# A change to a kernel

A Trainium2 kernel in Tile. Each change is traced through the code before it is run; then its result is given, and at the end why.

## The inputs

From the reference program:

~~~python
D_MODEL = 2048
BATCH = 1
SEQ = 256
DEPTH = 1
HEAD_DIM = 128
N_ATTN_HEADS = 8
ATTN_W = N_ATTN_HEADS * HEAD_DIM
DILATED_PATTERNS = ((128, 1), (512, 4), (2048, 16))
BAND_BLOCK = 128
N_GLA_HEADS = 4
GLA_DK = 128
GLA_DV = 256
GLA_KW = N_GLA_HEADS * GLA_DK
GLA_VW = N_GLA_HEADS * GLA_DV
GLA_GATE_RANK = 16
GLA_TAU = 16.0
GLA_CHUNK = 64
MIX_COLS = 3 * ATTN_W + 2 * GLA_KW + 2 * GLA_VW + GLA_GATE_RANK
N_MEM = 256
N_XATTN_HEADS = 4
XATTN_W = N_XATTN_HEADS * HEAD_DIM
D_FF = 5632
ROPE_THETA = 10000.0
EPS = 1e-6
NEG = -1e30
kernel_name = "hybrid_dilated_gla_macaron_layer"
_drawn_inputs = setup_inputs
def setup_inputs(seed: int = 0) -> dict:
    key = jax.random.key(seed)
    ks = iter(jax.random.split(key, 32))
    L = DEPTH
    def w(shape, fan_in):
        return jax.random.normal(next(ks), shape, jnp.float32) * (fan_in ** -0.5)
    def gain(shape):
        return 1.0 + 0.02 * jax.random.normal(next(ks), shape, jnp.float32)
    return {
        "x": jax.random.normal(next(ks), (BATCH, SEQ, D_MODEL), jnp.float32),
        "mem": jax.random.normal(next(ks), (BATCH, N_MEM, D_MODEL), jnp.float32),
        "ffn1_norm": gain((L, D_MODEL)),
        "ffn1_w_gate": w((L, D_MODEL, D_FF), D_MODEL),
        "ffn1_w_up": w((L, D_MODEL, D_FF), D_MODEL),
        "ffn1_w_down": w((L, D_FF, D_MODEL), D_FF),
        "mix_norm": gain((L, D_MODEL)),
        "w_in": w((L, D_MODEL, MIX_COLS), D_MODEL),
        "attn_q_norm": gain((L, HEAD_DIM)),
        "attn_k_norm": gain((L, HEAD_DIM)),
        "gla_w_gate2": w((L, GLA_GATE_RANK, GLA_KW), GLA_GATE_RANK),
        "gla_b_gate2": 0.01 * jax.random.normal(next(ks), (L, GLA_KW), jnp.float32),
        "gla_out_norm": gain((L, GLA_DV)),
        "w_out": w((L, ATTN_W + GLA_VW, D_MODEL), ATTN_W + GLA_VW),
        "xattn_norm": gain((L, D_MODEL)),
        "mem_norm": gain((L, D_MODEL)),
        "xattn_w_q": w((L, D_MODEL, XATTN_W), D_MODEL),
        "xattn_w_k": w((L, D_MODEL, XATTN_W), D_MODEL),
        "xattn_w_v": w((L, D_MODEL, XATTN_W), D_MODEL),
        "xattn_q_norm": gain((L, HEAD_DIM)),
        "xattn_k_norm": gain((L, HEAD_DIM)),
        "xattn_w_o": w((L, XATTN_W, D_MODEL), XATTN_W),
        "ffn2_norm": gain((L, D_MODEL)),
        "ffn2_w_gate": w((L, D_MODEL, D_FF), D_MODEL),
        "ffn2_w_up": w((L, D_MODEL, D_FF), D_MODEL),
        "ffn2_w_down": w((L, D_FF, D_MODEL), D_FF),
    }
def setup_inputs(seed=0):
    import zlib
    import numpy as np
    out = dict(_drawn_inputs(seed))
    spreads = {}
    factors = {'ffn1_norm': 5.372,
     'mix_norm': 3.38,
     'attn_q_norm': 8.0,
     'attn_k_norm': 8.0,
     'gla_b_gate2': 8.0,
     'gla_out_norm': 7.755,
     'xattn_norm': 8.0,
     'mem_norm': 8.0,
     'xattn_q_norm': 8.0,
     'xattn_k_norm': 8.0,
     'ffn2_norm': 7.815}
    for name, (base, spread) in spreads.items():
        noise = np.random.default_rng([zlib.crc32(name.encode()), seed]).standard_normal(out[name].shape)
        drawn = base * np.exp(spread * noise) if base else spread * noise
        out[name] = __import__('jax').numpy.asarray(drawn.astype(out[name].dtype))
    for name, factor in factors.items():
        out[name] = (out[name] * factor).astype(out[name].dtype)
    return out
~~~

## The kernel

This version passes the check below.

~~~python
from contextlib import ExitStack
import concourse.bass as bass
import concourse.tile as tile
from concourse import mybir
from concourse.masks import make_identity
from concourse._compat import with_exitstack
F32 = mybir.dt.float32
F32R = mybir.dt.float32r
U32 = mybir.dt.uint32
AF = mybir.ActivationFunctionType
ALU = mybir.AluOpType
AX = mybir.AxisListType
PSUM = bass.MemoryType.PSUM
P = 128
S = 256
TT = S // P
D = 2048
NC = D // 512
FF = 5632
NF = FF // 512
EPS = 1e-6
NEG = 1e30
HD = 128
CH = 64
WPRI = 200
WARM = 10
WB = 4
PR0 = 10
PR1 = 9
ATT = 4
XK = 7
MEML = 3
SCD = 1
SCI = 1
ROPE = 8
XPRI = 170
MEM0 = 2
MEMS = 3
UB = 34
SB = 6
FRAW = 3
FWB = 3
PARTS = ((0, 1, 2, 3), (4, 5, 6, 7), (8, 9, 10))
@with_exitstack
def layer_kernel(ctx: ExitStack, tc: tile.TileContext, A: dict, out: bass.AP):
    nc = tc.nc
    V, SC, G, PE, SY = nc.vector, nc.scalar, nc.gpsimd, nc.tensor, nc.sync
    con = ctx.enter_context(tc.tile_pool(name="con", bufs=1))
    wp = ctx.enter_context(tc.tile_pool(name="wp", bufs=3))
    sp = ctx.enter_context(tc.tile_pool(name="sp", bufs=SB))
    st = ctx.enter_context(tc.tile_pool(name="st", bufs=16))
    pa = ctx.enter_context(tc.tile_pool(name="pa", bufs=4, space=PSUM))
    pm = ctx.enter_context(tc.tile_pool(name="pm", bufs=4, space=PSUM))
    phase = {}
    def open_phase(name, half_step):
        phase.update(half_step=half_step, loads=0,
                     pool=tc.alloc_tile_pool(name=name, bufs=1, reuse_waits="tile"))
    def close_phase():
        phase["pool"].release()
    def U(shape, dt, name):
        return phase["pool"].tile(shape, dt, tag="u", name=name, bufs=UB)
    def FT(tag, bufs, shape, dt, name):
        return phase["pool"].tile(shape, dt, tag=tag, name=name, bufs=bufs)
    def W2(shape, name, dt=F32):
        return sp.tile(shape, dt, tag="w", name=name)
    def ST(n, name):
        return st.tile([P, n], F32, tag="st", name=name)
    def PM(shape, name):
        return pm.tile(shape, F32, tag="ps", name=name)
    pend = []
    def later(n, fn):
        pend.append([n, fn])
    def tick():
        due = []
        for e in pend:
            e[0] -= 1
            if e[0] <= 0:
                due.append(e)
        for e in due:
            pend.remove(e)
            e[1]()
    gain = con.tile([P, 82], F32, name="gain")
    xload, wload = [], []
    open_phase("half1", True)
    with tc.high_priority(100000):
        SY.dma_start(gain, A["gains"])
        for g in range(3):
            raw = wp.tile([P, 4, 512], F32, tag="raw", name="raw")
            wload.append(raw)
            step = 2 if g else 1
            xr = FT("h", 8, [P, 4, S], F32, "xr")
            xload.append(xr)
            for k in range(0, 4, step):
                SY.dma_start(xr[:, k:k + step], A["xT"][g, :, k:k + step])
                SY.dma_start(raw[:, k:k + step], A["ffn1_w_gate"][0, g, :, k:k + step])
    xs = [con.tile([P, TT, 512], F32, name=f"x{c}") for c in range(NC)]
    def load(W, c, g):
        if wload:
            return wload.pop(0)
        kn, n = W.shape[-2:]
        with tc.high_priority(WPRI):
            phase["loads"] += 1
            if phase["half_step"] and phase["loads"] % 2:
                raw = FT("raw", FRAW, [P, kn, n], F32, "raw")
            else:
                raw = wp.tile([P, kn, n], F32, tag="raw", name="raw")
            SY.dma_start(raw, W[c, g])
        return raw
    def split(wh, wl, src):
        SC.copy(wh, src)
        V.tensor_sub(wl, src, wh.bitcast(F32))
    def wgroup(W, c, g, fine=None):
        raw = load(W, c, g)
        n = W.shape[-1]
        kn = W.shape[-2]
        whole = phase["half_step"]
        m = kn if whole else kn // 2
        for h in range(1 if whole else 2):
            with tc.high_priority(WPRI):
                wh, wl = (FT(x, FWB if whole else WB, [P, m, n], F32R, x) for x in ("wh", "wl"))
                for i in range(m if fine else 1):
                    d = slice(i, i + 1) if fine else slice(0, m)
                    if fine:
                        fine(m * h + i)
                    split(wh[:, d], wl[:, d], raw[:, m * h + d.start:m * h + d.stop])
            ks = [(kn * g + m * h + kk, wh[:, kk], wl[:, kk]) for kk in range(m)]
            for i in range(0, m, kn // 2):
                yield ks[i:i + kn // 2]
    def mm3(acc, lhs, half, first, last, ts=range(TT), seeded=False):
        for t in ts:
            for i, (k, wh, wl) in enumerate(half):
                lh, ll = lhs(k, t)
                PE.matmul(acc[t], lh, wh, start=first and i == 0, stop=False, skip_group_check=seeded)
                PE.matmul(acc[t], lh, wl, start=False, stop=False, skip_group_check=seeded)
                PE.matmul(acc[t], ll, wh, start=False, stop=last and i == len(half) - 1, skip_group_check=seeded)
    def sums_of(ga, gb, put):
        (ah, al), (bh, bl) = ga, gb
        fa, fb = (FT("h", 8, [P, 4, S], F32, n) for n in ("fa", "fb"))
        V.tensor_add(fa, ah.bitcast(F32), al.bitcast(F32))
        V.tensor_add(fb, bh.bitcast(F32), bl.bitcast(F32))
        t0, t1 = slice(0, P), slice(P, S)
        sa, sb = (FT("h", 8, [P, 2, 4, P], F32, n) for n in ("sa", "sb"))
        V.tensor_sub(sa[:, 0], fa[:, :, t1], fb[:, :, t1])
        V.tensor_sub(sa[:, 1], sa[:, 0], fa[:, :, t0])
        V.tensor_sub(sb[:, 0], fa[:, :, t0], fa[:, :, t1])
        V.tensor_add(sb[:, 1], fb[:, :, t0], sa[:, 1])
        for i, x in enumerate((sa, sb)):
            split(*put(i), x)
    def product(acc, lhs, w, start):
        wh, wl = w
        first = start
        for i, j, w in ((0, 0, wh), (1, 0, wh), (0, 1, wl)):
            for k in range(4):
                PE.matmul(acc, lhs(k)[i], w[:, k], start=first, stop=j == 1 and k == 3, skip_group_check=not start)
                first = False
        tick()
    def strassen(Wl, cl, Wr, cr, lhs, ab, sums, groups):
        a, b = ab
        ral, rar = load(Wl, cl, a), load(Wr, cr, a)
        rbr, rbl = load(Wr, cr, b), load(Wl, cl, b)
        def parts(src):
            with tc.high_priority(WPRI):
                wh, wl = (FT(x, FWB, [P, 4, 512], F32R, x) for x in ("wh", "wl"))
                split(wh, wl, src)
            return wh, wl
        def add(dst, x, y):
            with tc.high_priority(WPRI):
                V.tensor_add(dst, x, y)
        def accumulate(dst, x):
            with tc.high_priority(WPRI):
                G.dma_start(dst, x, accum_op=ALU.add)
        def of(g, t):
            return lambda k: lhs(4 * g + k, t)
        def s_(i):
            return lambda k: tuple(x[:, i, k] for x in sums)
        x, y = PM([P, 512], "x"), PM([P, 512], "y")
        c0l, c0r, c1r = (pa.tile([P, 512], F32, tag="acc", name="acc") for _ in range(3))
        product(x, of(a, 0), parts(ral), True)
        with tc.high_priority(WPRI):
            SC.copy(c0l, x)
        add(ral, ral, rar)
        accumulate(rar, rbr)
        product(y, s_(0), parts(ral), True)
        with tc.high_priority(WPRI):
            ys = W2([P, 512], "ys")
            SC.copy(ys, y)
        add(ral, ral, rbr)
        product(x, s_(1), parts(ral), False)
        with tc.high_priority(WPRI):
            V.tensor_sub(c0r, ys, x)
        product(c0l, of(b, 0), parts(rbl), False)
        accumulate(ral, rbl)
        product(x, s_(2), parts(rar), False)
        with tc.high_priority(WPRI):
            V.tensor_sub(c1r, ys, x)
        product(c0r, s_(3), parts(rbr), False)
        accs = ((c0l, x), (c0r, c1r))
        for i, g in enumerate(groups):
            for acc, W, c in zip(accs, (Wl, Wr), (cl, cr)):
                for h, half in enumerate(wgroup(W, c, g)):
                    mm3(acc, lhs, half, False, i == len(groups) - 1 and h == 1, seeded=True)
                    tick()
                if i == 0 and W is Wl and c == cl:
                    product(x, of(b, 1), parts(ral), False)
        return accs
    def proj(W, c, lhs, groups, fine=None, last=False):
        n = W.shape[-1]
        acc = [pa.tile([P, n], F32, tag="acc", name="acc") for _ in range(TT)]
        groups = list(groups)
        for i, g in enumerate(groups):
            if fine and i:
                fine(4 * i)
            if last and i == len(groups) - 1:
                both = [w for half in wgroup(W, c, g) for w in half]
                for t in range(TT):
                    mm3(acc, lhs, both, i == 0, True, (t,))
                break
            for h, half in enumerate(wgroup(W, c, g, fine if i == 0 else None)):
                mm3(acc, lhs, half, i == 0 and h == 0, i == len(groups) - 1 and h == 1)
                tick()
        return acc
    def split_from_psum(hi, lo, ps):
        SC.copy(hi, ps)
        V.tensor_sub(lo, ps, hi.bitcast(F32))
    xT = {}
    def xtiles(c):
        hi = con.tile([P, 4, S], F32R, name=f"xTh{c}", tag=f"xTh{c}")
        lo = con.tile([P, 4, S], F32R, name=f"xTl{c}", tag=f"xTl{c}")
        xT[c] = (hi, lo)
        return hi, lo
    def packed_load(src, k0, n):
        xr = U([P, n, S], F32, "xr")
        SY.dma_start(xr, src[k0 // 4, :, k0 % 4:k0 % 4 + n])
        return xr
    def packed(xr, k0, n, hi, lo, g0):
        if n == 1:
            SC.activation(xr[:, 0], xr[:, 0], AF.Copy, scale=gain[:, g0 + k0:g0 + k0 + 1])
        else:
            G.tensor_tensor(xr, xr, gain[:, g0 + k0:g0 + k0 + n].unsqueeze(2).broadcast_to([P, n, S]), op=ALU.mult)
        SC.copy(hi, xr)
        V.tensor_sub(lo, xr, hi.bitcast(F32))
    def sumsq(c, src, ss):
        for t in range(TT):
            junk = W2([P, 512], "junk")
            SC.activation(junk, src[:, t], AF.Square, accum_out=ss[:, t, c:c + 1])
    def norm_chunk(c, src, g0, ss):
        sumsq(c, src, ss)
        def turn():
            hi, lo = xtiles(c)
            for t in range(TT):
                tp = PM([P, 4, P], "tp")
                for j in range(4):
                    PE.transpose(tp[:, j], src[:, t, j * P:(j + 1) * P], ident)
                xg = W2([P, 4, P], "xg")
                V.tensor_tensor(xg, tp, gain[:, g0 + 4 * c:g0 + 4 * c + 4].unsqueeze(2).broadcast_to([P, 4, P]),
                                op=ALU.mult)
                sl = slice(t * P, (t + 1) * P)
                SC.copy(hi[:, :, sl], xg)
                V.tensor_sub(lo[:, :, sl], xg, hi[:, :, sl].bitcast(F32))
        later(1, turn)
    def lhs_x(k, t):
        hi, lo = xT[k // 4]
        sl = slice(t * P, (t + 1) * P)
        return hi[:, k % 4, sl], lo[:, k % 4, sl]
    def rpow(dst, src):
        G.tensor_tensor(dst, src, mhalf[:, :src.shape[1]], op=ALU.pow)
    def rstd_of(ss, name):
        tot = ST(TT, name + "t")
        V.tensor_reduce(tot, ss, axis=AX.X, op=ALU.add)
        ms = ST(TT, name + "m")
        V.tensor_scalar(ms, tot, 1.0 / D, EPS, op0=ALU.mult, op1=ALU.add)
        r = con.tile([P, TT], F32, name=name)
        rpow(r, ms)
        return r
    def new_ss(name):
        return con.tile([P, TT, NC], F32, name=name)
    def ffn(pre, r, after, fine=None, last=False):
        wg, wu, wd = (A[f"{pre}_w_{n}"] for n in ("gate", "up", "down"))
        hT = {}
        def turn(f, hs):
            hi, lo = (FT("h", 8, [P, 4, S], F32R, n) for n in ("hTh", "hTl"))
            for t in range(TT):
                tp = PM([P, 4, P], "tp")
                for j in range(4):
                    PE.transpose(tp[:, j], hs[t][:, j * P:(j + 1) * P], ident)
                sl = slice(t * P, (t + 1) * P)
                split_from_psum(hi[:, :, sl], lo[:, :, sl], tp)
            hT[f] = (hi, lo)
        def lhs_h(k, t):
            sl = slice(t * P, (t + 1) * P)
            return tuple(p[:, k % 4, sl] for p in hT[k // 4])
        sums = None
        for part in PARTS:
            for f in part:
                if sums is None:
                    gate = proj(wg, f, lhs_x, range(4), fine)
                    if callable(r):
                        r = r()
                else:
                    gate, upv = strassen(wg, f, wu, f, lhs_x, (0, 1), sums, (2, 3))
                sg = []
                with tc.high_priority(WPRI):
                    for t in range(TT):
                        s = W2([P, 512], "sg")
                        SC.activation(s, gate[t], AF.Silu, scale=r[:, t:t + 1])
                        sg.append(s)
                if sums is None:
                    upv = proj(wu, f, lhs_x, range(4))
                hs = []
                with tc.high_priority(WPRI):
                    for t in range(TT):
                        h = W2([P, 512], "h")
                        V.scalar_tensor_tensor(h, upv[t], r[:, t:t + 1], sg[t], op0=ALU.mult, op1=ALU.mult)
                        hs.append(h)
                later(2, lambda f=f, hs=hs: turn(f, hs))
                if sums is None:
                    sums = tuple(FT(n, 1, [P, 4, 4, P], F32R, n) for n in ("sh", "sl"))
                    with tc.high_priority(WPRI):
                        sums_of(xT[0], xT[1], lambda i: tuple(p[:, 2 * i:2 * i + 2] for p in sums))
            end = part is PARTS[-1]
            for c in range(NC):
                acc = proj(wd, c, lhs_h, part, last=last and end and c == NC - 1)
                for t in range(TT):
                    V.scalar_tensor_tensor(xs[c][:, t], acc[t], 0.5, xs[c][:, t], op0=ALU.mult, op1=ALU.add)
                if end:
                    after(c)
    def head_scale(acc, r, r2, t, scale_in, sign, name):
        sq = W2([P, 4, HD], "sq")
        SC.activation(sq, acc.rearrange("p (h d) -> p h d", d=HD), AF.Square)
        ss = ST(4, name + "s")
        V.tensor_reduce(ss, sq, axis=AX.X, op=ALU.add)
        ms = ST(4, name + "m")
        a, b = (1.0, HD * EPS) if scale_in else (1.0 / HD, EPS)
        V.tensor_scalar(ms, ss, r2[:, t:t + 1], None, op0=ALU.mult)
        V.tensor_scalar(ms, ms, a, b, op0=ALU.mult, op1=ALU.add)
        rs = ST(4, name + "r")
        rpow(rs, ms)
        f = ST(4, name + "f")
        V.tensor_scalar(f, rs, r[:, t:t + 1], sign, op0=ALU.mult, op1=ALU.mult)
        return f
    def squared(r, name):
        r2 = con.tile([P, TT], F32, name=name)
        V.tensor_mul(r2, r, r)
        return r2
    mhalf = con.tile([P, P], F32, name="mhalf")
    V.memset(mhalf, -0.5)
    warm = ST(1, "warm")
    SC.activation(warm, mhalf[:, 0:1], AF.Silu)
    wps = PM([P, P], "wps")
    for i in range(WARM):
        PE.matmul(wps, mhalf, mhalf, start=True, stop=True)
    ident = con.tile([P, P], F32, name="ident")
    make_identity(nc, ident)
    def first(k):
        if k < 4:
            if k == 0:
                xtiles(0)
            hi, lo = xT[0]
            packed(xload[0][:, k:k + 1], k, 1, hi[:, k:k + 1], lo[:, k:k + 1], 0)
            if k == 3:
                xload.pop(0)
        else:
            with tc.high_priority(WPRI):
                hi, lo = xtiles(k // 4)
                if xload:
                    xr = xload.pop(0)
                else:
                    xr = FT("h", 8, [P, 4, S], F32, "xr")
                    SY.dma_start(xr, A["xT"][k // 4])
                for j in (0, 2):
                    packed(xr[:, j:j + 2], k + j, 2, hi[:, j:j + 2], lo[:, j:j + 2], 0)
    def load_x():
        ss1 = new_ss("ss1")
        for c in range(NC):
            with tc.high_priority(XPRI - 34 * c):
                SY.dma_start(xs[c], A["x"][0, :, c * 512:(c + 1) * 512].rearrange("(t p) d -> p t d", p=P))
            sumsq(c, xs[c], ss1)
        return rstd_of(ss1, "r1")
    ss2 = new_ss("ss2")
    ffn("ffn1", load_x, lambda c: norm_chunk(c, xs[c], 16, ss2), fine=first)
    r2 = rstd_of(ss2, "r2")
    close_phase()
    open_phase("middle", False)
    win = A["w_in"]
    r2sq = squared(r2, "r2sq")
    rq = con.tile([P, TT], F32, name="rq")
    V.tensor_scalar(rq, r2, float(HD) ** -0.5, None, op0=ALU.mult)
    graw = U([P, 16, 16], F32, "graw")
    SY.dma_start(graw, A["w_rank"])
    ghl = U([P, 16, 32], F32R, "ghl")
    SC.copy(ghl[:, :, 0:16], graw)
    V.tensor_sub(ghl[:, :, 16:32], graw, ghl[:, :, 0:16].bitcast(F32))
    wg2 = U([33, 512], F32, "wg2")
    SY.dma_start(wg2, A["w_rank2"])
    glrT = U([33, S], F32, "glrT")
    G.memset(glrT[32:33, :], 1.0)
    keep = U([P, P], F32, "keep")
    G.memset(keep, 1.0)
    G.memset(keep.rearrange("p (c j) -> p c j", j=CH)[:, :, 0:1], 0.0)
    hm = con.tile([P, 2], F32, name="hm")
    G.memset(hm, 0.0)
    G.memset(hm[0:CH, 0:1], 1.0)
    G.memset(hm[CH:P, 1:2], 1.0)
    cm = U([P, P], U32, "cm")
    SY.dma_start(cm, A["c_chunk"])
    gon = U([P, 256], F32, "gon")
    SY.dma_start(gon, A["gla_out_norm"][0].partition_broadcast(P))
    cnt = U([P, 384], F32, "cnt")
    SY.dma_start(cnt, A["c_count"])
    off = U([P, 384], F32, "off")
    SY.dma_start(off, A["c_mask"])
    def per_t(name):
        return [U([P, 4, P], F32, name) for _ in range(TT)]
    eb, enb, edec = per_t("eb"), per_t("enb"), per_t("edec")
    qeT, keT, kdT = per_t("qeT"), per_t("keT"), per_t("kdT")
    def gated(which, c):
        acc = proj(win, c, lhs_x, range(4))
        sc_ = []
        for t in range(TT):
            qs = U([P, 512], F32, "qs")
            SC.activation(qs, acc[t], AF.Copy, scale=(rq if which == "q" else r2)[:, t:t + 1])
            sc_.append(qs)
        def turn():
            for t in range(TT):
                tp = PM([P, 4, P], "tp")
                for j in range(4):
                    PE.transpose(tp[:, j], sc_[t][:, j * P:(j + 1) * P], ident)
                if which == "q":
                    V.tensor_mul(qeT[t], tp, eb[t])
                else:
                    V.tensor_mul(keT[t], tp, enb[t])
                    V.tensor_mul(kdT[t], tp, edec[t])
        return turn
    q_turn = gated("q", 6)
    r2b = con.tile([P, TT, 32], F32, name="r2b")
    V.tensor_copy(r2b, r2.unsqueeze(2).broadcast_to([P, TT, 32]))
    gps = PM([32, S], "gps")
    for k in range(16):
        hi, lo = xT[k // 4]
        PE.matmul(gps, ghl[:, k], hi[:, k % 4], start=(k == 0), stop=False)
        PE.matmul(gps, ghl[:, k], lo[:, k % 4], start=False, stop=(k == 15))
    rps = PM([32, S], "rps")
    for t in range(TT):
        PE.matmul(rps[:, t * P:(t + 1) * P], r2b[:, t], ident, start=True, stop=True)
    rrow = W2([32, S], "rrow")
    SC.copy(rrow, rps)
    V.tensor_mul(glrT[0:32, :], gps, rrow)
    def decays():
        zps, lzs = [], []
        for t in range(TT):
            zp = PM([P, 4, P], "zp")
            for h in range(4):
                PE.matmul(zp[:, h], wg2[:, h * P:(h + 1) * P], glrT[:, t * P:(t + 1) * P], start=True, stop=True)
            zps.append(zp)
        for t in range(TT):
            lz = U([P, 4, P], F32, "lz")
            SC.activation(lz, zps[t], AF.Abs)
            lzs.append(lz)
        for t in range(TT):
            SC.activation(lzs[t], lzs[t], AF.Exp, scale=-1.0)
        for t in range(TT):
            SC.activation(lzs[t], lzs[t], AF.Ln, bias=1.0)
        for t in range(TT):
            la = U([P, 4, P], F32, "la")
            V.scalar_tensor_tensor(la, zps[t], 0.0, lzs[t], op0=ALU.min, op1=ALU.subtract)
            cb = U([P, 4, P], F32, "cb")
            for h in range(4):
                V.tensor_tensor_scan(cb[:, h], keep, la[:, h], 0.0, op0=ALU.mult, op1=ALU.add)
            cb4 = cb.rearrange("p h (c j) -> p (h c) j", j=CH)
            bd = U([P, 8, CH], F32, "bd")
            V.tensor_tensor(bd, cb4[:, :, CH - 1:CH].broadcast_to([P, 8, CH]), cb4, op=ALU.subtract)
            SC.activation(eb[t], cb, AF.Exp, scale=1.0 / 16.0)
            SC.activation(enb[t], cb, AF.Exp, scale=-1.0 / 16.0)
            SC.activation(edec[t].rearrange("p h (c j) -> p (h c) j", j=CH), bd, AF.Exp, scale=1.0 / 16.0)
    later(1, decays)
    later(7, q_turn)
    k_turn = gated("k", 7)
    kd = []
    def kd_turn():
        for t in range(TT):
            tp = PM([P, 4, P], "tp")
            for j in range(4):
                PE.transpose(tp[:, j], kdT[t][:, j], ident)
            for c in range(2 if t == 0 else 1):
                k_ = U([P, 4, P], F32, "kd")
                SC.activation(k_, tp, AF.Copy, scale=hm[:, c:c + 1])
                kd.append(k_)
    at = per_t("at")
    for t in range(TT):
        G.memset(at[t], 0.0)
    def gated_scores():
        for t in range(TT):
            ap = PM([P, 4, P], "ap")
            for h in range(4):
                PE.matmul(ap[:, h], keT[t][:, h], qeT[t][:, h], start=True, stop=True)
            V.copy_predicated(at[t], cm.unsqueeze(1).broadcast_to([P, 4, P]), ap)
    later(1, k_turn)
    later(3, gated_scores)
    later(4, kd_turn)
    vg = [[U([P, 512], F32, "vg") for _ in range(TT)] for _ in range(2)]
    og = [[U([P, 512], F32, "og") for _ in range(TT)] for _ in range(2)]
    sts = {}
    orr = {}
    def states(p2):
        for c in range(3):
            t, j = c // 2, c % 2
            dsp = PM([P, 2, 256], "dsp")
            for hh in range(2):
                PE.matmul(dsp[:, hh], kd[c][:, 2 * p2 + hh], vg[p2][t][:, hh * 256:hh * 256 + 256], start=True, stop=True)
            sh = U([P, 2, 256], F32, "sh")
            if c == 0:
                SC.copy(sh, dsp)
            else:
                for hh in range(2):
                    V.scalar_tensor_tensor(sh[:, hh], sts[p2, c - 1][:, hh],
                                           eb[t][:, 2 * p2 + hh, j * CH + CH - 1:j * CH + CH], dsp[:, hh],
                                           op0=ALU.mult, op1=ALU.add)
            sts[p2, c] = sh
    def outputs(p2):
        oss = ST(4, "oss")
        for t in range(TT):
            op = PM([P, 2, 256], "op")
            for hh in range(2):
                h = 2 * p2 + hh
                PE.matmul(op[:, hh], at[t][:, h], vg[p2][t][:, hh * 256:hh * 256 + 256], start=True, stop=True)
                for c in (2 * t, 2 * t + 1):
                    if c:
                        rows = slice((c % 2) * CH, (c % 2) * CH + CH)
                        PE.matmul(op[rows, hh], qeT[t][:, h, rows], sts[p2, c - 1][:, hh], start=False,
                                  stop=False, skip_group_check=True)
            SC.copy(og[p2][t], op.rearrange("p a b -> p (a b)"))
            for hh in range(2):
                junk = W2([P, 256], "junk")
                SC.activation(junk, og[p2][t][:, hh * 256:hh * 256 + 256], AF.Square,
                              accum_out=oss[:, 2 * t + hh:2 * t + hh + 1])
        om = ST(4, "om")
        V.tensor_scalar(om, oss, 1.0 / 256, EPS, op0=ALU.mult, op1=ALU.add)
        rr = con.tile([P, 4], F32, name=f"orr{p2}")
        rpow(rr, om)
        orr[p2] = rr
    for p2 in range(2):
        acc = proj(win, 8 + p2, lhs_x, range(4))
        for t in range(TT):
            SC.activation(vg[p2][t], acc[t], AF.Copy, scale=r2[:, t:t + 1])
        later(1, lambda p2=p2: states(p2))
        later(3, lambda p2=p2: outputs(p2))
    mT = {}
    def gate_turn(p2, o2s):
        for t in range(TT):
            hi = U([P, 4, P], F32R, "mTh")
            lo = U([P, 4, P], F32R, "mTl")
            tp = PM([P, 4, P], "tp")
            for j in range(4):
                PE.transpose(tp[:, j], o2s[t][:, j * P:(j + 1) * P], ident)
            split_from_psum(hi, lo, tp)
            mT[2 + p2, t] = (hi, lo)
    for p2 in range(2):
        acc = proj(win, 10 + p2, lhs_x, range(4))
        o2s = []
        for t in range(TT):
            sr = W2([P, 2, 256], "sr")
            SC.activation(sr, acc[t].rearrange("p (a b) -> p a b", b=256), AF.Silu, scale=r2[:, t:t + 1])
            gs_ = W2([P, 2, 256], "gsr")
            G.tensor_tensor(gs_, sr, gon.unsqueeze(1).broadcast_to([P, 2, 256]), op=ALU.mult)
            o2 = U([P, 512], F32, "o2")
            for hh in range(2):
                vs = slice(hh * 256, hh * 256 + 256)
                V.scalar_tensor_tensor(o2[:, vs], og[p2][t][:, vs], orr[p2][:, 2 * t + hh:2 * t + hh + 1], gs_[:, hh],
                                       op0=ALU.mult, op1=ALU.mult)
            o2s.append(o2)
        later(2, lambda p2=p2, o2s=o2s: gate_turn(p2, o2s))
    gb = W2([P, 4, HD], "gb")
    SY.dma_start(gb.rearrange("p a d -> p (a d)"), A["rope_gains"].partition_broadcast(P))
    tab = per_t("tab")
    for t in range(TT):
        SY.dma_start(tab[t], A["c_rope"][t * P:(t + 1) * P])
        G.tensor_tensor(tab[t], tab[t], gb, op=ALU.mult)
    T = {}
    pn = {}
    def roped(which, g, i, c):
        acc = proj(win, c, lhs_x, range(4))
        qns = []
        for t in range(TT):
            f = head_scale(acc[t], r2, r2sq, t, which == "q", 1.0, which)
            un = W2([P, 4, 2, 64], "un")
            for h in range(4):
                SC.activation(un[:, h].rearrange("p s d -> p (s d)"), acc[t][:, h * HD:(h + 1) * HD], AF.Copy,
                              scale=f[:, h:h + 1])
            a_ = tab[t][:, 2 * i].unsqueeze(1).broadcast_to([P, 4, HD])
            t1 = W2([P, 4, HD], "t1")
            G.tensor_tensor(t1, un.rearrange("p h s d -> p h (s d)"), a_, op=ALU.mult)
            t2 = W2([P, 4, 2, 64], "t2")
            for s in range(2):
                b_ = tab[t][:, 2 * i + 1, 64 * s:64 * s + 64].unsqueeze(1).broadcast_to([P, 4, 64])
                V.tensor_tensor(t2[:, :, s], un[:, :, 1 - s], b_, op=ALU.mult)
            qn = U([P, 4, HD], F32, "qn")
            V.tensor_add(qn, t1, t2.rearrange("p h s d -> p h (s d)"))
            qns.append(qn)
        def turn():
            for h0 in (0, 2):
                tp = PM([P, 2, TT, P], "tp")
                for j in range(2):
                    for t in range(TT):
                        PE.transpose(tp[:, j, t], qns[t][:, h0 + j], ident)
                dst = U([P, 2, S], F32, which + "T")
                SC.copy(dst, tp.rearrange("p a t d -> p a (t d)"))
                T[which, g, h0] = dst
        later(ROPE, turn)
    def scores(g, h0):
        qT, kT = T["q", g, h0], T["k", g, h0]
        for j in range(2):
            h = h0 + j
            sc = PM([P, 384], "sc")
            PE.matmul(sc[:, 0:128], qT[:, j, 0:128], kT[:, j, 0:128], start=True, stop=True)
            PE.matmul(sc[:, 128:384], qT[:, j, 128:256], kT[:, j, :], start=True, stop=True)
            s_ = W2([P, 384], "s_")
            mn = ST(2, "mn")
            den = ST(2, "den")
            p_ = W2([P, 384], "p_")
            pc = U([P, 384], F32, "pc")
            for t, sl in ((0, slice(0, 128)), (1, slice(128, 384))):
                V.tensor_tensor_reduce(s_[:, sl], sc[:, sl], off[:, sl], 1.0, 3e38, ALU.add, ALU.min, mn[:, t:t + 1])
                SC.activation(p_[:, sl], s_[:, sl], AF.Exp, bias=mn[:, t:t + 1], scale=-1.0)
                V.scalar_tensor_tensor(pc[:, sl], p_[:, sl], 1.0, cnt[:, sl], op0=ALU.mult, op1=ALU.mult,
                                       accum_out=den[:, t:t + 1])
            rd = ST(2, "rd")
            V.reciprocal(rd, den)
            for t, sl in ((0, slice(0, 128)), (1, slice(128, 384))):
                SC.activation(pc[:, sl], pc[:, sl], AF.Copy, scale=rd[:, t:t + 1])
            pn[g, h] = pc
    def probs_turn(g):
        for h in range(4):
            tp = PM([P, 3, P], "tp")
            for j in range(3):
                PE.transpose(tp[:, j], pn[g, h][:, j * P:(j + 1) * P], ident)
            pT = U([P, 3, P], F32, "pT")
            SC.copy(pT, tp)
            pn[g, h] = pT
    def attend(g, va):
        for h0 in (0, 2):
            hi = U([P, 2, S], F32R, "mTh")
            lo = U([P, 2, S], F32R, "mTl")
            op = PM([P, 2, S], "op")
            for j in range(2):
                h = h0 + j
                hs = slice(h * HD, (h + 1) * HD)
                PE.matmul(op[:, j], va[0][:, hs], pn[g, h][:, 0:2].rearrange("p a b -> p (a b)"), start=True, stop=False)
                PE.matmul(op[:, j, 128:256], va[1][:, hs], pn[g, h][:, 2], start=False, stop=True)
            split_from_psum(hi, lo, op)
            mT[g, "h", h0] = (hi, lo)
    def values(g):
        acc = proj(win, 4 + g, lhs_x, range(4))
        va = []
        for t in range(TT):
            v_ = U([P, 512], F32, "va")
            SC.activation(v_, acc[t], AF.Copy, scale=r2[:, t:t + 1])
            va.append(v_)
        later(ATT, lambda: attend(g, va))
    def lhs_m(k, t):
        g = k // 4
        if g >= 2:
            return tuple(p[:, k % 4] for p in mT[g, t])
        return tuple(p[:, k % 2, t * P:(t + 1) * P] for p in mT[g, "h", k % 4 // 2 * 2])
    roped("q", 0, 0, 0)
    roped("k", 0, 1, 2)
    later(ROPE + SCD, lambda: scores(0, 0))
    later(ROPE + SCD + SCI, lambda: scores(0, 2))
    roped("q", 1, 0, 1)
    later(PR0, lambda: probs_turn(0))
    roped("k", 1, 1, 3)
    later(ROPE + SCD, lambda: scores(1, 0))
    later(ROPE + SCD + SCI, lambda: scores(1, 2))
    ssm = new_ss("ssm")
    mm = {}
    def mem_chunk(c):
        xrs = [packed_load(A["memT"], 4 * c + j, 2) for j in (0, 2)]
        def split():
            for j in (0, 2):
                hi = U([P, 2, S], F32R, "memh")
                lo = U([P, 2, S], F32R, "meml")
                packed(xrs[j // 2], 4 * c + j, 2, hi, lo, 48)
                mm[2 * c + j // 2] = (hi, lo)
        later(MEML, split)
    def mem_sq(c):
        for t in range(TT):
            mr = U([P, 512], F32, "mr")
            SY.dma_start(mr, A["mem"][0, t * P:(t + 1) * P, c * 512:(c + 1) * 512])
            junk = W2([P, 512], "junk")
            SC.activation(junk, mr, AF.Square, accum_out=ssm[:, t, c:c + 1])
    def lhs_mem(k, t):
        return tuple(p[:, k % 2, t * P:(t + 1) * P] for p in mm[k // 2])
    for c in range(NC):
        later(MEM0 + MEMS * c, lambda c=c: mem_chunk(c))
    values(0)
    later(PR1, lambda: probs_turn(1))
    values(1)
    for c in range(NC):
        later(1 + c, lambda c=c: mem_sq(c))
    def heads_T(acc, r, rsq, which, gcol, n):
        uns = []
        for t in range(TT):
            f = head_scale(acc[t], r, rsq, t, which == "q", -1.0 if which == "q" else 1.0, "x" + which)
            un = U([P, 4, HD], F32, "un")
            for h in range(4):
                SC.activation(un[:, h], acc[t][:, h * HD:(h + 1) * HD], AF.Copy, scale=f[:, h:h + 1])
            uns.append(un)
        def turn():
            for h0 in (0, 2):
                tp = PM([P, 2, TT, P], "tp")
                for j in range(2):
                    for t in range(TT):
                        PE.transpose(tp[:, j, t], uns[t][:, h0 + j], ident)
                dst = U([P, 2, S], F32, which + "T")
                SC.activation(dst, tp.rearrange("p a t d -> p a (t d)"), AF.Copy, scale=gain[:, gcol:gcol + 1])
                T["x" + which, h0] = dst
        later(n, turn)
    acc = proj(A["xattn_w_k"], 0, lhs_mem, range(4))
    rm = rstd_of(ssm, "rm")
    rmsq = squared(rm, "rmsq")
    heads_T(acc, rm, rmsq, "k", 81, XK)
    ss3 = new_ss("ss3")
    for c in range(NC):
        acc = proj(A["w_out"], c, lhs_m, (2, 3, 0, 1))
        for t in range(TT):
            V.tensor_add(xs[c][:, t], acc[t], xs[c][:, t])
        norm_chunk(c, xs[c], 32, ss3)
    r3 = rstd_of(ss3, "r3")
    r3sq = squared(r3, "r3sq")
    acc = proj(A["xattn_w_q"], 0, lhs_x, range(4))
    heads_T(acc, r3, r3sq, "q", 80, 3)
    xp = {}
    def xscores(h0):
        for h in (h0, h0 + 1):
            sc = PM([P, TT, S], "sc")
            for t in range(TT):
                PE.matmul(sc[:, t], T["xq", h0][:, h - h0, t * P:(t + 1) * P], T["xk", h0][:, h - h0], start=True, stop=True)
            mn = ST(2, "mn")
            V.tensor_reduce(mn, sc, axis=AX.X, op=ALU.min)
            den = ST(2, "den")
            p_ = U([P, TT, S], F32, "p_")
            for t in range(TT):
                SC.activation(p_[:, t], sc[:, t], AF.Exp, bias=mn[:, t:t + 1], scale=-1.0, accum_out=den[:, t:t + 1])
            rd = ST(2, "rd")
            V.reciprocal(rd, den)
            for t in range(TT):
                V.tensor_scalar(p_[:, t], p_[:, t], rd[:, t:t + 1], None, op0=ALU.mult)
            xp[h] = p_
    def xprobs_turn(h0):
        for h in (h0, h0 + 1):
            tp = PM([P, 2, TT, P], "tp")
            for t in range(TT):
                for j in range(2):
                    PE.transpose(tp[:, j, t], xp[h][:, t, j * P:(j + 1) * P], ident)
            pT = U([P, 2, S], F32, "pT")
            SC.copy(pT, tp.rearrange("p a b c -> p a (b c)"))
            xp[h] = pT
    later(4, lambda: xscores(0))
    later(5, lambda: xscores(2))
    later(6, lambda: xprobs_turn(0))
    later(7, lambda: xprobs_turn(2))
    ox = {}
    def xattend(h0, vm):
        hi = U([P, 2, S], F32R, "oh")
        lo = U([P, 2, S], F32R, "ol")
        op = PM([P, 2, S], "op")
        for a in range(2):
            for j in range(2):
                PE.matmul(op[:, a], vm[:, j, a * HD:(a + 1) * HD], xp[h0 + a][:, j], start=(j == 0), stop=(j == 1))
        split_from_psum(hi, lo, op)
        ox[h0 // 2] = (hi, lo)
    def lhs_o(k, t):
        return tuple(p[:, k % 2, t * P:(t + 1) * P] for p in ox[k // 2])
    for hv in range(2):
        acc = proj(A["xattn_w_v"], hv, lhs_mem, range(2))
        vm = U([P, TT, 256], F32, "vm")
        for t in range(TT):
            SC.activation(vm[:, t], acc[t], AF.Copy, scale=rm[:, t:t + 1])
        later(3 if hv == 0 else 1, lambda hv=hv, vm=vm: xattend(2 * hv, vm))
    ss4 = new_ss("ss4")
    wo = A["xattn_w_o"]
    for c in range(0, NC, 2):
        pair = (c, c + 1)
        acc = {d: [pa.tile([P, 512], F32, tag="acc", name="acc") for _ in range(TT)] for d in pair}
        gens = {d: wgroup(wo, d, 0) for d in pair}
        for h in range(2):
            for d in pair:
                mm3(acc[d], lhs_o, next(gens[d]), h == 0, h == 1)
                tick()
        for d in pair:
            for t in range(TT):
                V.tensor_add(xs[d][:, t], acc[d][t], xs[d][:, t])
            norm_chunk(d, xs[d], 64, ss4)
    r4 = rstd_of(ss4, "r4")
    close_phase()
    def store(c):
        for t in range(TT):
            SC.dma_start(out[0, t * P:(t + 1) * P, c * 512:(c + 1) * 512], xs[c][:, t])
    open_phase("half2", True)
    ffn("ffn2", r4, store, last=True)
    close_phase()
    assert not pend
def _pack(w, n=512):
    import numpy as np
    w = np.asarray(w)
    kn = 2048 // n
    K, N = w.shape
    return np.ascontiguousarray(w.reshape(K // (P * kn), kn, P, N // n, n).transpose(3, 0, 2, 1, 4))
def _columns(x):
    import numpy as np
    return np.ascontiguousarray(np.asarray(x).T.reshape(NC, 4, P, S).transpose(0, 2, 1, 3))
def _layouts(a):
    import numpy as np
    a = {k: np.asarray(v) for k, v in a.items()}
    r = {"x": a["x"], "mem": a["mem"], "xT": _columns(a["x"][0]), "memT": _columns(a["mem"][0])}
    for n in ("ffn1_w_gate", "ffn1_w_up", "ffn1_w_down", "w_out", "xattn_w_q", "xattn_w_k", "xattn_w_o",
              "ffn2_w_gate", "ffn2_w_up", "ffn2_w_down"):
        r[n] = _pack(a[n][0])
    r["xattn_w_v"] = _pack(a["xattn_w_v"][0], 256)
    r["w_in"] = _pack(a["w_in"][0][:, :6144])
    r["w_rank"] = np.ascontiguousarray(a["w_in"][0][:, 6144:].reshape(16, P, 16).transpose(1, 0, 2))
    r["w_rank2"] = np.concatenate([a["gla_w_gate2"][0], a["gla_w_gate2"][0], a["gla_b_gate2"]], axis=0)
    cols = [a[n][0].reshape(16, P).T for n in ("ffn1_norm", "mix_norm", "xattn_norm", "mem_norm", "ffn2_norm")]
    cols += [a[n].T for n in ("xattn_q_norm", "xattn_k_norm")]
    r["gains"] = np.ascontiguousarray(np.concatenate(cols, axis=1))
    r["gla_out_norm"] = a["gla_out_norm"]
    g = []
    for n in ("attn_q_norm", "attn_k_norm"):
        v = a[n][0]
        g += [v, v[64:], v[:64]]
    r["rope_gains"] = np.concatenate(g)
    return r
def _constants():
    import numpy as np
    half = HD // 2
    inv = np.float32(10000.0) ** (-np.arange(half, dtype=np.float32) / np.float32(half))
    ang = np.arange(S, dtype=np.float32)[:, None] * inv.astype(np.float32)[None, :]
    cos, sin = np.cos(ang), np.sin(ang)
    a, b = np.concatenate([cos, cos], 1), np.concatenate([-sin, sin], 1)
    rope = np.stack([-a, -b, a, b], axis=1).astype(np.float32)
    i, j = np.arange(S)[:, None], np.arange(S)[None, :]
    cnt = np.zeros((S, S), np.float32)
    for w, r in ((128, 1), (512, 4), (2048, 16)):
        cnt += (j <= i) & ((i - j) % r == 0) & ((i - j) // r <= w // r)
    cnt = np.concatenate([cnt[:P, :P], cnt[P:]], axis=1)
    mask = np.where(cnt > 0, 0.0, NEG).astype(np.float32)
    k, q = np.arange(P)[:, None], np.arange(P)[None, :]
    chunk = ((k <= q) & (k // CH == q // CH)).astype(np.uint32)
    return {"c_rope": rope, "c_count": cnt, "c_mask": mask, "c_chunk": chunk}
def kernel(**inputs):
    import numpy as _np
    import concourse.bacc as _bacc
    import concourse.tile as _tile
    from concourse import mybir as _mybir
    from concourse.bass_utils import run_bass_kernel_spmd as _run
    nc = _bacc.Bacc("TRN2", target_bir_lowering=False, num_devices=1)
    arrays, args = {}, {}
    for name, a in list(_layouts(inputs).items()) + list(_constants().items()):
        a = _np.ascontiguousarray(a)
        arrays[f"in_{name}_dram"] = a
        args[name] = nc.dram_tensor(f"in_{name}_dram", a.shape, _mybir.dt.from_np(a.dtype), kind="ExternalInput").ap()
    out = nc.dram_tensor("out_0_dram", (1, S, D), F32, kind="ExternalOutput").ap()
    with _tile.TileContext(nc) as tc:
        layer_kernel(tc, args, out)
    r = _run(nc, [arrays], core_ids=[0])
    return r.results[0]["out_0_dram"]
~~~

## The check

Each version is built for the chip and then run in the instruction-level simulator with its race detector on. The run must end, and the outputs must be finite and agree with the reference within bounds. A version can fail by a data race, a semaphore race, a deadlock, NaN or inf, wrong values, a read of memory that it has not written, or a refusal by the build. The simulator fills memory that was never written with NaN and refuses most reads of bytes that still belong to an earlier tile. Tile gives a tile its slot at its first write; tiles of one tag take their slots in the order in which the code first writes them, while other ready work may be reordered; a deadlock over slots is found when the kernel is built. The race detector takes semaphore waits and drains, with what follows from them, as order. Queue order serves between TensorE's matmuls and transposes, except in the row-tile case below; on another engine it does not order a compute instruction's write after an earlier compute instruction's read, whatever the distance. It also counts as data races, when nothing orders them, two engines on one PSUM bank and 32-partition quadrant, reads included; two matmuls from different row tiles of one tiling mode into one bank and quadrant; and two Pool instructions in which different Q7 cores both read or both write the same 16 partitions, the cores being counted from each operand's start partition. A wait on an engine's compute instruction covers its earlier compute instructions. Most reads of SBUF or PSUM bytes last written under another tensor's name are refused, padding included.

## Change 1, to the kernel above

~~~diff
--- before.py
+++ after.py
@@ -36,7 +36,7 @@
 XPRI = 170
 MEM0 = 2
 MEMS = 3
-UB = 34
+UB = 24
 SB = 6
 FRAW = 3
 FWB = 3
~~~

### Trace

1. The diff has one hunk: `UB = 34` becomes `UB = 24`. It is read only in `U(...)`, as `bufs=UB` for tag "u" of the phase pool. U tiles occur only in phase "middle". No PSUM bank, shape, index, operand or instruction changes. The tag loses ten slots of at most 2 KiB per partition (`[P, 4, P]`, `[P, 2, S]` and `[P, 512]` F32 are each 2048 bytes), so space only shrinks.

2. Does the start of the middle phase fit? The first tiles are graw, ghl, wg2, glrT, keep, cm, gon, cnt, off (9), then qs twice (11). `decays` adds lz twice, then la, cb, bd, eb, enb, edec for each t. Without any release that makes 25. However, graw ends once ghl is written, ghl ends at the `gps` matmuls and wg2 and glrT end at the `zp` matmuls, all issued before la, so at most 21 are needed. This closes.

3. Does the gated part fit? After `decays`: cm, gon, cnt, off, qs 2, eb 2, enb 2, edec 2 = 12. `q_turn` swaps qs for qeT. The k qs pair gives 14 and `at` gives 16. `k_turn` writes keT and kdT, at most 20, then releases qs, enb and edec, leaving 14. kd 3 replaces kdT, and keT and cm also end, leaving gon, cnt, off, eb 2, qeT 2, at 2, kd 3 = 12. vg 2, sh 3 and og 2 bring 19. Even if the second vg pair overlaps, that is 21. After `outputs(1)`: gon, cnt, off, og 4 = 7. This fits.

4. The gates leave mT. `gate_turn` writes mTh and mTl for each t, 4 per p2, 8 in all. `lhs_m` reads them only in the `w_out` projections, so they stay live. With cnt, off and tab 2 this is 12.

5. The roped projections have 8 ticks each, and `ROPE = 8`. q0's qn pair gives 14; its turn replaces it by qT. k0's pair gives 16, and q1's pair gives 18. In k1's projection, `scores(0,0)` and `scores(0,2)` write two pc each, peaking at 20; the q0 and k0 transposes end, giving 18. k1's qn gives 20, and tab then ends: cnt 1, off 1, mT 8, pc 4, qT 2, qn 2 = 18.

6. Ticks of `values(0)`. At tick 2, `probs_turn(0)` exchanges pc for pT (one extra for a moment), and `mem_chunk(0)` loads two xr: 20. At tick 5 `mem_chunk(1)` stands ahead of the newly appended `split` in `pend`, so two more xr are loaded: 22. Then `split` of chunk 0 writes hi and lo: 24, and after `packed` xr0 ends: 23. The second hi gives 24, and the second lo would need slot 25. The xr it splits is released only after `V.tensor_sub(lo, xr, ...)`, which writes that very lo.

7. Can another live tile end first? The 24 are cnt, off, mT 8, pT 4, qT 2, k1's qn 2, chunk 1's xr 2, chunk 0's first hi/lo 2, its second xr and hi. cnt and off wait for `scores(1, ...)`, whose pc tiles come later in tag order. pT waits for `attend(0, va)`, which needs va, also later in the tag. qn ends at k1's turn, whose `dst` tiles are later too. The xr of chunk 1 ends only after its own hi/lo. mT ends in `w_out`. Nothing releases a slot without a later first write of the same tag.

8. A check independent of the tick arithmetic. `mm` holds 4 chunks × 2 × (hi, lo) = 16 tiles, read by `lhs_mem` for `xattn_w_k` and again by `proj(A["xattn_w_v"], hv, lhs_mem, range(2))`, which comes after `w_out`. During `w_out`, `lhs_m` reads 8 gated tiles plus two `attend` calls × 4 = 16, in every column c. Could the scheduler move `xattn_w_v` ahead of `w_out`? Its operands depend on nothing from it, but its acc tiles come later in tag "acc", and its results go to vm, a later U tile. The memory tiles and mT are thus 32 at once, and `heads_T` for k adds `dst` twice: 34. That equals the old constant and exceeds 24 by ten.

9. Would too few slots instead give stale data? A tile receives a slot only when an earlier one is released, so the shortage becomes a wait, not an overwrite. The wait is on a reader that itself lies behind the unslotted write. Pool size is no obstacle, since the allocation is smaller, and no operand rule changes.

10. Weighing: the shortage is certain on every schedule, because 32 simultaneously needed tiles cannot share 24 slots and tag order is kept. By the count it is first met in `split` of memory chunk 0, during `values(0)`. No race or value fault precedes it. The forecast is a slot deadlock, found while the kernel is built.

Verdict before the run: it deadlocks (chance of passing: 2 in 100).

### Result

The version deadlocked.

~~~text
DeadlockException: Deadlock detected!
Tile meml_6974 (needed by I-6977, InstTensorTensor from kernel.py::241) is waiting for a slot of tag 'u' of pool 'middle' (bufs=24); all of that tag's slots are held by cnt_4734, mTh_5759, mTh_5768, mTh_5937, mTh_5946, mTl_5760, mTl_5769, mTl_5938, mTl_5947, memh_6890, memh_6895, memh_6968, memh_6973, meml_6891, meml_6896, meml_6969, off_4736, pT_6810, pT_6816, pT_6822, pT_6828, xr_6888, xr_6964, xr_6966.
Tile acc_7238 (needed by I-7246, InstMatmult from kernel.py::133) is waiting for a slot of tag 'acc' (without tag= or offset=, a tile's tag is its name) of pool 'pa' (bufs=4); all of that tag's slots are held by acc_6770, acc_6771, acc_6982, acc_6983.
Tile wh_7384 (needed by I-7386, InstTensorCopy from kernel.py::110) is waiting for a slot of tag 'wh' (without tag= or offset=, a tile's tag is its name) of pool 'middle' (bufs=4); all of that tag's slots are held by wh_7242, wh_7290, wh_7316, wh_7340.
Tile raw_7527 (needed by I-7528, InstDMACopy from kernel.py::107) is waiting for a slot of tag 'raw' (without tag= or offset=, a tile's tag is its name) of pool 'wp' (bufs=3); all of that tag's slots are held by raw_7382, raw_7416, raw_7493.
If the tiles on a line above must be live at the same time, raise bufs= for their tag or give some of them another tag.
  line 862, in kernel: with _tile.TileContext(nc) as tc:
~~~

## Why change 1 failed

Another version passed the same check. Against the failing version (the hunks that bear on the fault; 6 others are left out):

~~~diff
--- before.py
+++ after.py
@@ -36,7 +35,7 @@
 XPRI = 170
 MEM0 = 2
 MEMS = 3
-UB = 24
+UB = 36
 SB = 6
 FRAW = 3
 FWB = 3
~~~

`UB = 24` sets `bufs=UB` for tag "u". The message names `meml_6974` and lists 24 holders: cnt, off, 8 mTh/mTl, 4 pT, 4 memh, 3 meml and 3 xr. At the 8th tick of `values(0)`, `mem_chunk(2)` has loaded `xr_6964` and `xr_6966`, then `split` of chunk 1 runs. Its second `lo` is `meml_6974`. `xr_6888`, by its place likely chunk 1's second load, is read by the same `V.tensor_sub(lo, xr, hi.bitcast(F32))` that needs the slot.

No other holder can leave: the mem tiles serve `lhs_mem` and mT serves `w_out`; chunk 2's two xr wait for their own `split`; pT waits for `attend`, which needs `va`; cnt and off wait for the `pc` work of `scores(1, ...)`. Those tiles come later in the tag. The rule, that tiles of one tag are first written in code order, comes from the stated check; the message confirms the full tag. The acc, wh and raw lines are likely consequences: the held acc pairs wait to be drained into `va`.

Later demand is higher still: 16 mem, 16 mT and the two `dst` tiles of `heads_T` for k make 34, which the passing kernel's `UB = 34` held. In the repair `UB = 36` gives the tag slots enough for that; its six other hunks are not printed. The first kernel, which differs from the failing one only in `UB = 34`, passed as well, so the cut alone makes the fault.

On a chip. The build stops while the instructions are being ordered, so no program exists and nothing reaches a chip.

The trace in hindsight. Step 8 decided it: 16 memory tiles, 16 mT tiles and two `dst` make 34, against 24. Step 7 is false in "Nothing releases a slot without a later first write of the same tag", and so in counting qn as stuck. The `dst` tiles of k1's turn are indeed later, but the turn's transposes read qn and write PSUM, so they need no U slot and can run ahead. Steps 6 and 10 are therefore false in placing the stop at chunk 0's second lo: its four tiles `memh_6890`, `meml_6891`, `memh_6895`, `meml_6896` are held. The stop is at chunk 1's second lo, after chunk 2's loads. No qn, qT or kT is among the holders, so the `scores(1, ...)` matmuls likely ran ahead as well. The cause and kind of failure were right.

To carry over. When a shared tag's `bufs` is cut, count the tiles that must be live together at the widest point, here `mm` with `mT` across `w_out`; to place the first stop, let reads that write only PSUM run ahead and release their inputs.
